# A change to a kernel

A Trainium2 kernel in Tile for eight cores. Each change is traced through the code before it is run; then its result is given, and at the end why.

## The inputs

From the reference program:

~~~python
D_MODEL = 2048
BATCH = 1
SEQ = 512
DEPTH = 1
CTX_LEN = 256
GRID_W = 64
D_MIX = D_MODEL
W_CONV = D_MIX // 2
W_LRU = D_MIX - W_CONV
N_CONV_GROUPS = 16
N_LRU_HEADS = 16
LRU_HEAD_DIM = W_LRU // N_LRU_HEADS
CONV_A_WIDTH = 3
CONV_A_LEFT = 1
CONV_B_WIDTH = 4
CONV_B_LEFT = 2
LRU_C = 8.0
N_DIR = 2
D_IN_PROJ = 4 * W_CONV + 2 * W_LRU
EPS = 1e-6
kernel_name = "hybrid_conv_rglru_parallel_heads_dit"
_drawn_inputs = setup_float32
def setup_float32(seed: int = 0) -> dict:
    key = jax.random.key(0)
    ks = jax.random.split(key, 20)
    f = jnp.float32
    nrm = lambda k, s, sc: jax.random.normal(k, s, f) * sc
    a0 = jax.random.uniform(ks[17], (DEPTH, N_DIR, W_LRU), f, 0.9, 0.999)
    s = a0 ** (1.0 / LRU_C)
    lru_lambda = jnp.log(s) - jnp.log1p(-s)
    return {
        "x": nrm(ks[0], (BATCH, SEQ, D_MODEL), 1.0),
        "c": nrm(ks[1], (BATCH, D_MODEL), 1.0),
        "ctx": nrm(ks[2], (BATCH, CTX_LEN, D_MODEL), 1.0),
        "c_ctx": nrm(ks[3], (D_MODEL,), 1.0),
        "norm_g": 1.0 + nrm(ks[4], (DEPTH, D_MODEL), 0.02),
        "w_ada": nrm(ks[5], (DEPTH, D_MODEL, 3 * D_MODEL), 0.5 * D_MODEL ** -0.5),
        "b_ada": nrm(ks[6], (DEPTH, 3 * D_MODEL), 0.02),
        "w_in": nrm(ks[7], (DEPTH, D_MODEL, D_IN_PROJ), D_MODEL ** -0.5),
        "w_conv_a": nrm(ks[8], (DEPTH, CONV_A_WIDTH, W_CONV), CONV_A_WIDTH ** -0.5),
        "w_conv_b": nrm(ks[9], (DEPTH, CONV_B_WIDTH, W_LRU), CONV_B_WIDTH ** -0.5),
        "b_conv_b": nrm(ks[10], (DEPTH, W_LRU), 0.02),
        "lru_wa": nrm(ks[11], (DEPTH, N_DIR, N_LRU_HEADS, LRU_HEAD_DIM, LRU_HEAD_DIM), LRU_HEAD_DIM ** -0.5),
        "lru_ba": nrm(ks[12], (DEPTH, N_DIR, W_LRU), 0.02),
        "lru_wx": nrm(ks[13], (DEPTH, N_DIR, N_LRU_HEADS, LRU_HEAD_DIM, LRU_HEAD_DIM), LRU_HEAD_DIM ** -0.5),
        "lru_bx": nrm(ks[14], (DEPTH, N_DIR, W_LRU), 0.02),
        "lru_lambda": lru_lambda,
        "w_out": nrm(ks[15], (DEPTH, D_MIX, D_MODEL), D_MIX ** -0.5),
        "final_g": 1.0 + nrm(ks[16], (D_MODEL,), 0.02),
    }
def setup_float32(seed=0):
    import zlib
    import numpy as np
    out = dict(_drawn_inputs(seed))
    spreads = {}
    factors = {'norm_g': 5.216,
     'lru_ba': 200.0,
     'lru_bx': 200.0,
     'final_g': 22.976,
     'ctx': 48.584,
     'c_ctx': 64.0,
     'b_conv_b': 64.0,
     'lru_lambda': 24.328,
     'w_conv_b': 7.345,
     'lru_wa': 8.0,
     'lru_wx': 8.0}
    for name, (base, spread) in spreads.items():
        noise = np.random.default_rng([zlib.crc32(name.encode()), seed]).standard_normal(out[name].shape)
        drawn = base * np.exp(spread * noise) if base else spread * noise
        out[name] = __import__('jax').numpy.asarray(drawn.astype(out[name].dtype))
    for name, factor in factors.items():
        out[name] = (out[name] * factor).astype(out[name].dtype)
    return out
def setup_inputs():
    return {k: jnp.asarray(v).astype(jnp.bfloat16) for k, v in setup_float32(0).items()}
~~~

## The kernel

This version passes the check below. Lines that stand in the diff are not repeated here, as marked.

~~~python
import concourse.bass as bass
from concourse import mybir
from concourse.libnrt import CoreAddress, get_dma_mask_from_physical, logical_to_physical_core_id
from concourse.masks import make_identity
from concourse.replica_groups import get_cc_xor_peer_info
BF = mybir.dt.bfloat16
F32 = mybir.dt.float32
ACT = mybir.ActivationFunctionType
ALU = mybir.AluOpType
ALL = ("core_a", "core_b", "hbm")
COLS = ("hbm", "core_a", "core_b")
GROUPS = [list(range(8))]
EPS = 1e-6
POOL = [mybir.EngineType.Pool]
def input_shard_spec():
    return {
        "x": (None, None, "hbm"),
        "ctx": (None, None, "hbm"),
        "norm_g": (None, COLS),
        "w_in": (None, "hbm", None),
        "w_conv_a": (None, None, ALL),
        "w_conv_b": (None, None, ALL),
        "b_conv_b": (None, ALL),
        "lru_wa": (None, None, ALL, None, None),
        "lru_wx": (None, None, ALL, None, None),
        "lru_ba": (None, None, ALL),
        "lru_bx": (None, None, ALL),
        "lru_lambda": (None, None, ALL),
        "w_out": (None, None, COLS),
        "final_g": (COLS,),
    }
def physical(arm, rank):
    return logical_to_physical_core_id(arm.logical - arm.logical % 8 + rank, arm.node_id_4)
def kernel(tc, ins, outs):
    nc = tc.nc
    out = outs[0]
    with (
        tc.sbuf_pool(name="sb", bufs=1) as sb,
        tc.psum_pool(name="ps", bufs=1) as ps,
        tc.manual_schedule(),
    ):
        V, A, G, T = nc.vector, nc.scalar, nc.gpsimd, nc.tensor
        dma = nc.sync.dma_start
        def after(inst, other):
            tc.add_manual_dep(
                inst.ins, other.ins.name, mybir.DependencyInfo(mybir.DependencyClass.Sync, mybir.DependencyReason.DATA), reason="pace the loads"
            )
            return inst
        xt = [sb.tile([128, 1024], BF, name=f"xt{i}") for i in range(6)]
        crow = sb.tile([128, 2, 16], BF, name="crow")
        def xload(i):
            src = ins["x"][0, 128 * i : 128 * i + 128, :] if i < 4 else ins["ctx"][0, 128 * i - 512 : 128 * i - 384, :]
            return dma(out=xt[i][:], in_=src)
        wssf = sb.tile([128, 16, 2, 129], F32, name="wss")
        wss = wssf[:].bitcast(BF)
        rfinf = wssf[:].rearrange("p k s c -> p (k s) c")
        rfin = rfinf.bitcast(BF)
        rss = sb.tile([128, 6], F32, name="rss")
        allS = sb.tile([128, 8, 4], F32, name="allS")
        allH = sb.tile([128, 8, 4], F32, name="allH")
        rv_ = {s: sb.tile([128, 512], BF, name=f"rv{s}") for s in range(6)}
# ... lines 62 to 78 stand in the diff
        pidT = T.partition_id()
        own = (pidT % 2) * 128
        oth = 128 - own
        colT = (pidT // 2) * 256
        pidV = V.partition_id()
        halfV = pidV % 2
        colV = halfV * 8 + (pidV // 2) * 2
        with tc.collective(
            replica_groups=GROUPS,
# ... lines 88 to 99 stand in the diff
                    cc.remote_dma(dst, src, remote_sem=cc.sems[sem], pid=peer.peer_pid, routing_id=peer.peer_routing_id, dma_engine_mask=peer.peer_dma_mask)
                cc.wait_inc(cc.sems[sem], 16, acquire=[dst])
            def allgather(dst, src, sem):
                inc = cc.remote_dma_broadcast_einops(dst, src, remote_sem=cc.sems[sem], repeat="R p f -> S p R f")
# ... lines 104 to 113 stand in the diff
            vc = sb.tile([128, 259], BF, name="vc")
            G.memset(vl[:], 0.0)
            G.memset(vc[:], 0.0)
            onesp = sb.tile([128, 67], F32, name="onesp")
            G.memset(onesp[:], 0.0)
# ... lines 119 to 191 stand in the diff
            half = lambda t: t[:].rearrange("p (j h) f -> p j h f", h=2)[:, :, bass.ds(halfV, 1), :].rearrange("p j h f -> p j (h f)")
            V.tensor_copy(sown[:], half(allS))
            sq3 = sumsq(3)
            pair_send(rss[:, 0:4], ss[:, 0:4], 0)
            scl = lambda t, k, v: t[:, k // 2, (k % 2) * 2 + v : (k % 2) * 2 + v + 1]
            hT = sb.tile([128, 8, 512], BF, name="hT")
            hT2 = sb.tile([128, 8, 512], BF, name="hT2")
            hTc = sb.tile([128, 8, 256], BF, name="hTc")
            for k in range(8):
                if k % 4 < 2:
# ... lines 202 to 210 stand in the diff
                p = bank(f"p{s}")
                pmm(p, s, off, hT2 if x is None else x, 0, 512, last, **kw)
                return p
# ... lines 214 to 352 stand in the diff
            qs = sb.tile([128, 512], BF, name="qs")
            av = [sb.tile([128, 768], F32, name=f"av{d}") for d in range(2)]
            tau = [sb.tile([128, 768], F32, name=f"tau{d}") for d in range(2)]
            st = [sb.tile([128, 768], BF, name=f"st{d}") for d in range(2)]
            bv = [sb.tile([128, 768], BF, name=f"bv{d}") for d in range(2)]
            ix = [sb.tile([128, 768], BF, name=f"ix{d}") for d in range(2)]
            hv = [sb.tile([128, 768], BF, name=f"hv{d}") for d in range(2)]
            def gates(lat, d):
                lo_x, n = (256, 512) if lat else (0, 256)
                for w in range(2):
                    pg = bank("pg", "A")
# ... lines 364 to 442 stand in the diff
            bg = sb.tile([128, 512], BF, name="bg")
            for t in range(2):
                puo = bank("puo")
                pmm(puo, 2, own, hT2, 256 * t, 256, last=False)
                fold(puo, rv_[2][:, hs(t)], 256)
                pbo = bank("pbo")
                pmm(pbo, 0, own, hT2, 256 * t, 256, last=False)
                fold(pbo, rv_[0][:, hs(t)], 256)
                ct = cu[:, 4 * t : 4 * t + 4, :]
                V.tensor_tensor(ct[:, :, 1:65], r4(puo[:, 0:256]), r4(cs[:, hs(t)]), op=ALU.mult)
                pz = bank("pz")
                for j in range(3):
                    T.matmul(r4(pz[:, 0:256]), dga[:, j, :], ct[:, :, j : j + 64], start=(j == 0), stop=(j == 2))
                V.tensor_mul(bg[:, hs(t)], pbo[:, 0:256], gs[:, hs(t)])
                V.tensor_mul(ya[t][:], pz[:, 0:256], bg[:, hs(t)])
                allgather(yall[0][:, :, hs(t)], ya[t][:], 13 + t)
            osbf = sb.tile([128, 4, 129], F32, name="osb")
            osb = osbf[:].bitcast(BF)
            sqo = sb.tile([128, 256], BF, name="sqo")
            po = [ps.tile([128, 256], F32, name=f"po{i}", tag="A", bufs=4) for i in range(4)]
            def out_b(i):
                T.matmul(po[i][:], ident[:], xt[i][:, bass.ds(colT, 256)], start=True, stop=False)
                for r in range(8):
                    T.matmul(po[i][:], yall[1][:, r, 128 * i : 128 * i + 128], wout[:, 8 + r, :], start=False, stop=False)
            def out_a(i):
                for r in range(8):
                    T.matmul(po[i][:], yall[0][:, r, 128 * i : 128 * i + 128], wout[:, r, :], start=False, stop=(r == 7))
            tot = sb.tile([128, 4], F32, name="tot")
            fin = [sb.tile([128, 8, 256], BF, name=f"fin{i}", tag=f"win{(4, 5, 3, 1)[i]}") for i in range(4)]
            def ship(i):
                A.activation(sqo[:], po[i][:], ACT.Square, accum_out=osbf[:, i, 128:129])
                V.tensor_mul(osb[:, i, 0:256], po[i][:], fgb[:])
                for arm in tc.SwitchCoreId(POOL, n=128):
                    me = arm.logical % 8
                    dst = physical(arm, 0)
                    addr = CoreAddress.from_physical(dst)
                    slot = (me % 2) * 4 + me // 2
                    cc.remote_dma(
                        rfinf[:, 8 * i + slot, :],
                        osbf[:, i, :],
                        remote_sem=cc.sems[15 + i],
                        pid=addr.pnc,
                        routing_id=addr.rid,
                        dma_engine_mask=get_dma_mask_from_physical(physical(arm, me), dst),
                    )
                    if me == 0:
                        total = sum(bin(get_dma_mask_from_physical(physical(arm, r), dst)).count("1") for r in range(8))
                        cc.wait_inc(cc.sems[15 + i], total, acquire=[rfinf[:, 8 * i : 8 * i + 8, :]])
            def finish(i, between=None):
                V.tensor_reduce(
                    tot[:, i : i + 1], rfinf[:, 8 * i : 8 * i + 8, 128:129].rearrange("p a b -> p (a b)"), axis=mybir.AxisListType.X, op=ALU.add
                )
                A.activation(tot[:, i : i + 1], tot[:, i : i + 1], ACT.Sqrt, scale=1.0 / 2048, bias=eps[:])
                if between is not None:
                    ship(between)
                V.reciprocal(tot[:, i : i + 1], tot[:, i : i + 1])
                for e in range(2):
                    V.tensor_scalar_mul(fin[i][:, 4 * e : 4 * e + 4, :], rfin[:, 8 * i + 4 * e : 8 * i + 4 * e + 4, 0:256], tot[:, i : i + 1])
                    dma(out=out[0, 128 * i : 128 * i + 128, 1024 * e : 1024 * e + 1024], in_=fin[i][:, 4 * e : 4 * e + 4, :].rearrange("p a b -> p (a b)"))
            out_b(0)
            out_b(1)
            out_a(0)
            ship(0)
            out_a(1)
            ship(1)
            out_b(2)
            out_a(2)
            finish(0, 2)
            out_b(3)
            out_a(3)
            finish(1, 3)
            finish(2)
            finish(3)
~~~

## The check

Each version is built for the chip and then run in the instruction-level simulator with its race detector on. The run must end, and the outputs must be finite and agree with the reference within bounds. A version can fail by a data race, a semaphore race, a deadlock, NaN or inf, wrong values, a read of memory that it has not written, or a refusal by the build. The simulator fills memory that was never written with NaN and refuses most reads of bytes that still belong to an earlier tile. Tile gives a tile its slot at its first write; tiles of one tag take their slots in the order in which the code first writes them, while other ready work may be reordered; a deadlock over slots is found when the kernel is built. The race detector takes semaphore waits and drains, with what follows from them, as order. Queue order serves between TensorE's matmuls and transposes, except in the row-tile case below; on another engine it does not order a compute instruction's write after an earlier compute instruction's read, whatever the distance. It also counts as data races, when nothing orders them, two engines on one PSUM bank and 32-partition quadrant, reads included; two matmuls from different row tiles of one tiling mode into one bank and quadrant; and two Pool instructions in which different Q7 cores both read or both write the same 16 partitions, the cores being counted from each operand's start partition. A wait on an engine's compute instruction covers its earlier compute instructions. Most reads of SBUF or PSUM bytes last written under another tensor's name are refused, padding included.

## Change 1, to the kernel above

~~~diff
--- before.py
+++ after.py
@@ -62,17 +62,22 @@
         rvc = sb.tile([128, 256], BF, name="rvc")
         rbias = sb.tile([128, 2], F32, name="rbias")
         yall = [sb.tile([128, 8, 512], BF, name="yall0"), sb.tile([128, 8, 512], BF, name="yall1")]
-        G.memset(wssf[:, :, :, 128:129], 0.0)
+        G.memset(wssf[:, :, 0, 128:129], 0.0)
+        prow = sb.tile([52, 128], BF, name="prow")
         xload(0)
         dma(out=crow[:, 0, :], in_=ins["c"][0, :].rearrange("(p k) -> p k", k=16))
-        xload(1)
+        dma(out=prow[2:50, :], in_=ins["b_ada"][0, :].rearrange("(j p) -> j p", p=128))
+        dma(out=prow[50:52, :], in_=ins["lru_lambda"][0])
+        dma(out=prow[0:2, :], in_=ins["norm_g"][0, :].rearrange("(j p) -> j p", p=128))
         dma(out=crow[:, 1, :], in_=ins["c_ctx"][:].rearrange("(p k) -> p k", k=16))
         adav = ins["w_ada"][0, :, :].rearrange("(p k) c -> p k c", k=16)
-        def adaload(eng, col, s, h):
-            return eng.dma_start(out=wss[:, 8 * h : 8 * h + 8, s, 0:256], in_=adav[:, 8 * h : 8 * h + 8, bass.ds(col + 2048 * s, 256)])
+        wgt = sb.tile([128, 16, 256], BF, name="wsc", tag="wgt")
         pidA = A.partition_id()
         colA = (pidA % 2) * 1024 + (pidA // 2) * 256
-        prow = sb.tile([50, 128], BF, name="prow")
+        for h in range(2):
+            A.dma_start(out=wgt[:, 8 * h : 8 * h + 8, :], in_=adav[:, 8 * h : 8 * h + 8, bass.ds(colA + 2048, 256)])
+        for i in range(1, 4):
+            xload(i)
         pid = nc.sync.partition_id()
         jS = pid // 2
         colS = (pid % 2) * 1024 + jS * 256
@@ -88,12 +93,7 @@
             shared_outs=[t[:] for t in (rss, allS, allH, rvc, rbias, *yall, *rv_.values(), wssf)],
             sems=20,
         ) as cc:
-            adaload(A, colA, 1, 0)
-            adaload(A, colA, 1, 1)
-            xload(2)
-            xload(3)
-            A.dma_start(out=prow[0:2, :], in_=ins["norm_g"][0, :].rearrange("(j p) -> j p", p=128))
-            A.dma_start(out=prow[2:50, :], in_=ins["b_ada"][0, :].rearrange("(j p) -> j p", p=128))
+            xload(4)
             def pair_send(dst, src, sem):
                 for arm in tc.SwitchCoreId(POOL, n=128):
                     peer = get_cc_xor_peer_info(arm.logical, 1, node_id_4=arm.node_id_4)
@@ -104,10 +104,12 @@
                 cc.wait_inc(cc.sems[sem], inc, acquire=[dst])
             ident = sb.tile([128, 128], BF, name="ident")
             make_identity(nc, ident[:])
+            ones = sb.tile([128, 128], BF, name="ones")
+            G.memset(ones[:], 1.0)
             eps = sb.tile([128, 1], F32, name="eps")
             G.memset(eps[:], EPS)
-            ones = sb.tile([128, 128], BF, name="ones")
-            G.memset(ones[:], 1.0)
+            mhalf = sb.tile([128, 6], F32, name="mhalf")
+            G.memset(mhalf[:], -0.5)
             wbd = sb.tile([128, 2, 2, 128], BF, name="wbd")
             G.memset(wbd[:], 0.0)
             vl = sb.tile([128, 8, 67], F32, name="vl")
@@ -119,73 +121,79 @@
             G.memset(onesp[:, 2:66], 1.0)
             cu = sb.tile([128, 8, 66], BF, name="cu")
             G.memset(cu[:], 0.0)
+            G.memset(wssf[:, :, 1, :], 0.0)
             junk = sb.tile([128, 1], F32, name="junk")
-            mhalf = sb.tile([128, 6], F32, name="mhalf")
-            G.memset(mhalf[:], -0.5)
             sqa = sb.tile([128, 1024], BF, name="sqa")
             sqv = sb.tile([128, 1024], BF, name="sqv")
             ss = sb.tile([128, 6], F32, name="ss")
             rs = sb.tile([128, 6], F32, name="rs")
-            xh = [sb.tile([128, 1024], BF, name=f"xh{i}") for i in range(2)]
             def sumsq(i):
                 if i % 2 == 0:
                     return A.activation(sqa[:], xt[i][:], ACT.Square, accum_out=ss[:, i : i + 1])
                 return V.scalar_tensor_tensor(sqv[:], xt[i][:], 1.0, xt[i][:], op0=ALU.mult, op1=ALU.mult, accum_out=ss[:, i : i + 1])
             def rstd(lo, hi):
-                G.tensor_tensor(rs[:, lo:hi], ss[:, lo:hi], rss[:, lo:hi], op=ALU.add)
-                G.tensor_scalar(rs[:, lo:hi], rs[:, lo:hi], 1.0 / 2048, EPS, op0=ALU.mult, op1=ALU.add)
+                V.tensor_add(rs[:, lo:hi], ss[:, lo:hi], rss[:, lo:hi])
+                V.tensor_scalar(rs[:, lo:hi], rs[:, lo:hi], 1.0 / 2048, EPS, op0=ALU.mult, op1=ALU.add)
                 G.tensor_tensor(rs[:, lo:hi], rs[:, lo:hi], mhalf[:, lo:hi], op=ALU.pow)
             def bank(name, tag="B"):
                 return ps.tile([128, 512], F32, name=name, tag=tag, bufs=4)
-            warm = bank("warm", "A")
+            warm = bank("warm")
             def spin(n):
                 for _ in range(n):
                     T.matmul(warm[:], ident[:], xt[0][:, 0:512], start=True, stop=True)
             th = sb.tile([128, 2, 16], F32, name="th")
             sc2 = sb.tile([128, 16, 2], BF, name="sc2")
             ch = sb.tile([128, 2, 16], F32, name="ch")
-            A.activation(junk[:], eps[:], ACT.Tanh)
-            sumsq(0)
-            A.activation(th[:], crow[:], ACT.Tanh, scale=0.5)
-            V.tensor_scalar(ch[:], crow[:], 0.5, None, op0=ALU.mult)
-            sumsq(1)
-            for v in range(2):
-                V.scalar_tensor_tensor(sc2[:, :, v], th[:, v, :], 1.0, ch[:, v, :], op0=ALU.add, op1=ALU.mult)
+            prm = sb.tile([128, 4], F32, name="prm")
+            bad = sb.tile([128, 3, 2], F32, name="bad")
+            b1 = sb.tile([128, 2], F32, name="b1")
+            sp = sb.tile([128, 2], F32, name="sp")
+            m4 = sb.tile([128, 2], F32, name="m4")
+            p2 = sb.tile([128, 2], F32, name="p2")
+            ppr = ps.tile([128, 52], BF, name="ppr", tag="B", bufs=4)
+            tpk = [ps.tile([128, 2, 512], BF, name=f"tpk{m}", tag="A", bufs=4) for m in range(4)]
             win = [sb.tile([128, 8, 256], BF, name=f"win{s}", tag=f"win{s}") for s in range(6)]
             wv = ins["w_in"][0, :, :].rearrange("(k p) c -> p k c", p=128)
             def winload(s, k0=0, k1=8):
                 return dma(out=win[s][:, k0:k1, :], in_=wv[:, k0:k1, bass.ds(jS * 256 + 1024 * s, 256)])
-            tpk = [ps.tile([128, 2, 512], BF, name=f"tpk{m}", tag="A", bufs=4) for m in range(4)]
+            ms = sb.tile([128, 2, 2], F32, name="ms")
+            msh = sb.tile([128, 2, 2], F32, name="msh")
+            def ada(w, pa):
+                for j in range(2):
+                    for k in range(16):
+                        last = T.matmul(pa[:, j, :], w[:, k, 128 * j : 128 * j + 128], sc2[:, k, :], start=(k == 0), stop=(k == 15))
+                return last
+            spin(2)
+            T.transpose(ppr[:], prow[:], ident[0:52, 0:52])
+            spin(9)
+            A.activation(junk[:], eps[:], ACT.Softplus)
+            V.tensor_scalar(ch[:], crow[:], 0.5, None, op0=ALU.mult)
+            V.tensor_copy(prm[:, 0:2], ppr[:, 0:2])
+            V.tensor_copy(prm[:, 2:4], ppr[:, 50:52])
+            V.tensor_copy(bad[:], ppr[:, 2:50].rearrange("p (s q) -> p s q", s=3)[:, :, bass.ds(colV, 2)])
+            V.tensor_scalar_add(b1[:], bad[:, 1, :], 1.0)
+            A.activation(sp[:], prm[:, 2:4], ACT.Softplus, scale=-1.0)
+            A.activation(th[:], crow[:], ACT.Tanh, scale=0.5)
+            V.tensor_scalar_mul(m4[:], sp[:], -4.0)
+            V.tensor_scalar_mul(p2[:], sp[:], 2.0)
+            for v in range(2):
+                V.scalar_tensor_tensor(sc2[:, :, v], th[:, v, :], 1.0, ch[:, v, :], op0=ALU.add, op1=ALU.mult)
+            sumsq(0)
+            pa = ps.tile([128, 2, 2], F32, name="pas", tag="B", bufs=4)
+            lastpa = ada(wgt, pa)
+            spin(3)
             def xtrans(i):
                 for k in range(8):
                     T.transpose(tpk[k // 2][:, k % 2, 128 * i : 128 * i + 128], xt[i][:, 128 * k : 128 * k + 128], ident[:])
-            ms = sb.tile([128, 2, 2], F32, name="ms")
-            msh = sb.tile([128, 2, 2], F32, name="msh")
-            def ada(s, pa):
-                for j in range(2):
-                    for k in range(16):
-                        last = T.matmul(pa[j][:], wss[:, k, s, 128 * j : 128 * j + 128], sc2[:, k, :], start=(k == 0), stop=(k == 15))
-                return last
-            ppr = ps.tile([128, 50], BF, name="ppr", tag="B", bufs=4)
-            pa = [ps.tile([128, 2], F32, name=f"pas{j}", tag="B", bufs=4) for j in range(2)]
-            spin(14)
-            xtrans(0)
-            xtrans(1)
-            T.transpose(ppr[:], prow[:], ident[0:50, 0:50])
-            lastpa = ada(1, pa)
-            prm = sb.tile([128, 2], F32, name="prm")
-            bad = sb.tile([128, 3, 2], F32, name="bad")
-            b1 = sb.tile([128, 2], F32, name="b1")
-            V.tensor_copy(prm[:], ppr[:, 0:2])
-            V.tensor_copy(bad[:], ppr[:, 2:50].rearrange("p (s q) -> p s q", s=3)[:, :, bass.ds(colV, 2)])
-            V.tensor_scalar_add(b1[:], bad[:, 1, :], 1.0)
             for j in range(2):
-                V.tensor_scalar(ms[:, j, :], pa[j][:], b1[:, j : j + 1], prm[:, j : j + 1], op0=ALU.add, op1=ALU.mult)
+                V.tensor_scalar(ms[:, j, :], pa[:, j, :], b1[:, j : j + 1], prm[:, j : j + 1], op0=ALU.add, op1=ALU.mult)
             allgather(allS[:], ms[:].rearrange("p a b -> p (a b)"), 10)
             after(winload(4, 0, 4), lastpa)
             winload(4, 4, 8)
-            xtrans(2)
-            xtrans(3)
+            xload(5)
+            for i in range(4):
+                xtrans(i)
+            sumsq(1)
             sumsq(2)
             sown = sb.tile([128, 4, 4], F32, name="sown")
             shown = sb.tile([128, 4, 4], F32, name="shown")
@@ -202,9 +210,9 @@
                     V.tensor_scalar_mul(hT[:, k, :], tpk[k // 2][:, k % 2, :], scl(sown, k, 0))
                 else:
                     A.activation(hT[:, k, :], tpk[k // 2][:, k % 2, :], ACT.Identity, scale=scl(sown, k, 0))
-            def pmm(p, s, off, x, lo, n, last=True, ks=(0, 1, 2, 3, 4, 5, 6, 7)):
+            def pmm(p, s, off, x, lo, n, last=True, ks=(0, 1, 2, 3, 4, 5, 6, 7), first=True):
                 for k in ks:
-                    T.matmul(p[:, 0:n], win[s][:, k, bass.ds(off, 128)], x[:, k, lo : lo + n], start=(k == ks[0]), stop=(k == ks[-1] and last))
+                    T.matmul(p[:, 0:n], win[s][:, k, bass.ds(off, 128)], x[:, k, lo : lo + n], start=(first and k == ks[0]), stop=(k == ks[-1] and last))
             def fold(p, src, n=512):
                 T.matmul(p[:, 0:n], ident[:], src, start=False, stop=True)
             def proj(s, off, x=None, last=True, **kw):
@@ -214,139 +222,149 @@
             sn = {s: sb.tile([128, 512], BF, name=f"sn{s}") for s in range(6)}
             snc = sb.tile([128, 256], BF, name="snc")
             r8 = lambda ap: ap.rearrange("p (a b) -> p a b", a=8)
-            after(winload(5), sq3)
-            xload(4)
-            xload(5)
-            prow2 = sb.tile([14, 128], BF, name="prow2")
+            after(dma(out=wss[:, 0:8, 0, 0:256], in_=adav[:, 0:8, bass.ds(colS, 256)]), sq3)
+            dma(out=wss[:, 8:16, 0, 0:256], in_=adav[:, 8:16, bass.ds(colS, 256)])
+            prow2 = sb.tile([12, 128], BF, name="prow2")
             dma(out=prow2[0:2, :], in_=ins["lru_ba"][0])
             dma(out=prow2[2:4, :], in_=ins["lru_bx"][0])
-            dma(out=prow2[4:6, :], in_=ins["lru_lambda"][0])
-            dma(out=prow2[6:9, :], in_=ins["w_conv_a"][0])
-            dma(out=prow2[9:13, :], in_=ins["w_conv_b"][0])
-            dma(out=prow2[13:14, :], in_=ins["b_conv_b"][:, :])
-            early = (2, 3, 0, 1, 6, 7, 4, 5)
-            pvp = proj(4, oth, hT, ks=early)
-            ev4 = A.activation(sn[4][:], pvp[:], ACT.Identity)
-            rstd(0, 4)
-            dR = sb.tile([128, 4, 128], BF, name="dR")
-            for i in range(4):
-                G.tensor_scalar(dR[:, i, :], ident[:], rs[:, i : i + 1], None, op0=ALU.mult)
-            pair_send(rv_[4][:], sn[4][:], 2)
-            after(adaload(nc.sync, colS, 0, 0), ev4)
-            adaload(nc.sync, colS, 0, 1)
+            dma(out=prow2[4:7, :], in_=ins["w_conv_a"][0])
+            dma(out=prow2[7:11, :], in_=ins["w_conv_b"][0])
+            dma(out=prow2[11:12, :], in_=ins["b_conv_b"][:, :])
+            winload(5)
             for h in range(2):
                 for w, nm in enumerate(("lru_wa", "lru_wx")):
                     dma(out=wbd[64 * h : 64 * h + 64, :, w, 64 * h : 64 * h + 64], in_=ins[nm][0, :, h].rearrange("d i j -> i d j"))
-            winload(3)
-            pvo = proj(4, own, hT, last=False)
-            pR = bank("pR", "A")
-            T.matmul(pR[:], ones[:], dR[:].rearrange("p a b -> p (a b)"), start=True, stop=True)
-            Rb = sb.tile([128, 512], BF, name="Rb")
-            A.activation(Rb[:], pR[:], ACT.Identity)
+            spin(4)
+            pvp = proj(4, oth, hT, ks=(2, 3, 0, 1, 6, 7, 4, 5))
+            rstd(0, 4)
             sumsq(4)
-            for k in range(4):
-                V.tensor_mul(hT2[:, k, :], hT[:, k, :], Rb[:])
-            for k in range(4, 8):
-                G.tensor_mul(hT2[:, k, :], hT[:, k, :], Rb[:])
-            pqp = proj(5, oth, hT)
-            fold(pvo, rv_[4][:])
-            ppr2 = ps.tile([128, 14], BF, name="ppr2", tag="A", bufs=4)
-            T.transpose(ppr2[:], prow2[:], ident[0:14, 0:14])
-            prq = sb.tile([128, 14], F32, name="prq")
-            V.tensor_copy(prq[:], ppr2[:])
-            sp = sb.tile([128, 2], F32, name="sp")
-            A.activation(sp[:], prq[:, 4:6], ACT.Softplus, scale=-1.0)
-            A.activation(junk[:], sp[:, 0:1], ACT.Tanh)
             sumsq(5)
+            ev4 = A.activation(sn[4][:], pvp[:], ACT.Identity)
+            pair_send(rv_[4][:], sn[4][:], 2)
             pair_send(rss[:, 4:6], ss[:, 4:6], 1)
-            A.activation(sn[5][:], pqp[:], ACT.Identity)
-            pair_send(rv_[5][:], sn[5][:], 3)
-            pqo = proj(5, own, hT)
-            pah = [ps.tile([128, 2], F32, name=f"pah{j}", tag="A", bufs=4) for j in range(2)]
-            ada(0, pah)
-            hb = sb.tile([128, 4], F32, name="hb")
-            wb = lambda j: prq[:, 9 + j : 10 + j]
-            acl = sb.tile([128, 8, 64], F32, name="acl")
-            def tap(j):
-                V.scalar_tensor_tensor(acl[:], vl[:, :, j : j + 64], wb(j), acl[:], op0=ALU.mult, op1=ALU.add)
-            V.tensor_tensor(vl[:, :, 2:66], r8(pvo[:]), r8(Rb[:]), op=ALU.mult)
-            V.tensor_scalar_mul(hb[:], prq[:, 0:4], 0.5)
-            V.tensor_scalar(acl[:], vl[:, :, 0:64], wb(0), prq[:, 13:14], op0=ALU.mult, op1=ALU.add)
-            for j in range(2):
-                lastmod = V.tensor_scalar(msh[:, j, :], pah[j][:], bad[:, 0, j : j + 1], None, op0=ALU.add)
-            allgather(allH[:], msh[:].rearrange("p a b -> p (a b)"), 11)
-            after(winload(1), lastmod)
-            rstd(4, 6)
-            tap(1)
-            for i in range(2):
-                V.tensor_scalar_mul(xh[i][:], xt[4 + i][:], rs[:, 4 + i : 5 + i])
-            V.tensor_copy(shown[:], half(allH))
-            shb = sb.tile([128, 8], BF, name="shb")
-            V.tensor_copy(shb[:].rearrange("p (a b) -> p a b", a=4), shown[:, :, 0::2])
-            pbias = ps.tile([128, 2, 2], F32, name="pbias", tag="A", bufs=4)
-            for m in range(2):
-                for g, s in ((0, 4), (1, 5)):
-                    for k in range(8):
-                        T.matmul(pbias[:, m, g : g + 1], win[s][:, k, 128 * m : 128 * m + 128], shb[:, k : k + 1], start=(k == 0), stop=(k == 7))
-            bsb = sb.tile([128, 2, 2], F32, name="bsb")
-            def shift(k):
-                if k in (4, 5):
-                    A.activation(hT2[:, k, :], hT2[:, k, :], ACT.Identity, bias=scl(shown, k, 0))
-                else:
-                    (G if k == 7 else V).tensor_scalar(hT2[:, k, :], hT2[:, k, :], scl(shown, k, 0), None, op0=ALU.add)
-            for k in (4, 5, 0, 1):
-                shift(k)
-            V.tensor_copy(bsb[:, 1, :], pbias[:, bass.ds(1 - halfV, 1), :].rearrange("p a b -> p (a b)"))
-            bcp = V.tensor_copy(bsb[:, 0, :], pbias[:, bass.ds(halfV, 1), :].rearrange("p a b -> p (a b)"))
-            pair_send(rbias[:], bsb[:, 1, :], 4)
-            for k in (7, 2, 3, 6):
-                shift(k)
-            wgt = sb.tile([128, 16, 256], BF, name="wgt")
-            after(dma(out=wgt[:], in_=adav[:, :, bass.ds(colS + 4096, 256)]), bcp)
+            dR = sb.tile([128, 6, 128], BF, name="dR")
+            for i in range(4):
+                V.tensor_scalar_mul(dR[:, i, :], ident[:], rs[:, i : i + 1])
             tpc = [ps.tile([128, 4, 256], BF, name=f"tpc{m}", tag="A", bufs=4) for m in range(2)]
             for i in range(2):
                 for k in range(8):
-                    T.transpose(tpc[k // 4][:, k % 4, 128 * i : 128 * i + 128], xh[i][:, 128 * k : 128 * k + 128], ident[:])
-            tap(2)
-            pgp = proj(3, oth, ks=(0, 4, 1, 2, 5, 3, 6, 7))
+                    T.transpose(tpc[k // 4][:, k % 4, 128 * i : 128 * i + 128], xt[4 + i][:, 128 * k : 128 * k + 128], ident[:])
+            pvo = bank("pvo")
+            pmm(pvo, 4, own, hT, 0, 512, last=False, ks=(0, 1, 2, 3))
+            pR = bank("pR", "A")
+            T.matmul(pR[:], ones[:], dR[:, 0:4, :].rearrange("p a b -> p (a b)"), start=True, stop=True)
+            pmm(pvo, 4, own, hT, 0, 512, last=False, ks=(4, 5, 6, 7), first=False)
             for k in range(4):
-                V.tensor_scalar(hTc[:, k, :], tpc[0][:, k, :], scl(sown, k, 1), scl(shown, k, 1), op0=ALU.mult, op1=ALU.add)
-                A.activation(hTc[:, 4 + k, :], tpc[1][:, k, :], ACT.Identity, scale=scl(sown, 4 + k, 1), bias=scl(shown, 4 + k, 1))
-            tap(3)
-            evg = A.activation(sn[3][:], pgp[:], ACT.Identity)
-            pair_send(rv_[3][:], sn[3][:], 6)
+                V.tensor_scalar_mul(hTc[:, k, :], tpc[0][:, k, :], scl(sown, k, 1))
+                A.activation(hTc[:, 4 + k, :], tpc[1][:, k, :], ACT.Identity, scale=scl(sown, 4 + k, 1))
+            Rb = sb.tile([128, 768], BF, name="Rb")
+            A.activation(Rb[:, 0:512], pR[:], ACT.Identity)
+            rstd(4, 6)
+            for k in range(3):
+                V.tensor_mul(hT2[:, k, :], hT[:, k, :], Rb[:, 0:512])
+            ppr2 = ps.tile([128, 12], BF, name="ppr2", tag="A", bufs=4)
+            T.transpose(ppr2[:], prow2[:], ident[0:12, 0:12])
+            pah = ps.tile([128, 2, 2], F32, name="pah", tag="A", bufs=4)
+            ada(wss[:, :, 0, :], pah)
+            for j in range(2):
+                lastmod = V.tensor_scalar(msh[:, j, :], pah[:, j, :], bad[:, 0, j : j + 1], None, op0=ALU.add)
+            allgather(allH[:], msh[:].rearrange("p a b -> p (a b)"), 11)
+            fold(pvo, rv_[4][:])
+            for i in (4, 5):
+                V.tensor_scalar_mul(dR[:, i, :], ident[:], rs[:, i : i + 1])
+            prq = sb.tile([128, 12], F32, name="prq")
+            V.tensor_copy(prq[:], ppr2[:])
+            pRc = bank("pRc", "A")
+            T.matmul(pRc[:, 0:256], ones[:], dR[:, 4:6, :].rearrange("p a b -> p (a b)"), start=True, stop=True)
+            A.activation(Rb[:, 512:768], pRc[:, 0:256], ACT.Identity)
             pcx = bank("pcx", "A")
             pmm(pcx, 4, oth, hTc, 0, 256)
             A.activation(snc[:], pcx[:, 0:256], ACT.Identity)
             pair_send(rvc[:], snc[:], 5)
+            for k in (6, 7):
+                G.tensor_mul(hT2[:, k, :], hT[:, k, :], Rb[:, 0:512])
             pcv = bank("pcv", "A")
             pmm(pcv, 4, own, hTc, 0, 256)
+            hb = sb.tile([128, 4], F32, name="hb")
+            wah = sb.tile([128, 3], F32, name="wah")
+            wb = lambda j: prq[:, 7 + j : 8 + j]
+            bcv = prq[:, 11:12]
+            acl = sb.tile([128, 8, 64], F32, name="acl")
+            def tap(j):
+                V.scalar_tensor_tensor(acl[:], vl[:, :, j : j + 64], wb(j), acl[:], op0=ALU.mult, op1=ALU.add)
+            for k in (3, 4, 5):
+                V.tensor_mul(hT2[:, k, :], hT[:, k, :], Rb[:, 0:512])
+            V.tensor_tensor(vl[:, :, 2:66], r8(pvo[:]), r8(Rb[:, 0:512]), op=ALU.mult)
+            V.tensor_copy(shown[:], half(allH))
+            shb = sb.tile([128, 8, 2], BF, name="shb")
+            V.tensor_copy(shb[:].rearrange("p a v -> p (a v)"), shown[:].rearrange("p a b -> p (a b)"))
+            def shift(k):
+                if k >= 4:
+                    A.activation(hT2[:, k, :], hT2[:, k, :], ACT.Identity, bias=scl(shown, k, 0))
+                else:
+                    V.tensor_scalar(hT2[:, k, :], hT2[:, k, :], scl(shown, k, 0), None, op0=ALU.add)
+            pbias = ps.tile([128, 2, 2], F32, name="pbias", tag="A", bufs=4)
+            for m in range(2):
+                for k in range(8):
+                    T.matmul(pbias[:, m, :], win[4][:, k, 128 * m : 128 * m + 128], shb[:, k, :], start=(k == 0), stop=(k == 7))
+            bsb = sb.tile([128, 2, 2], F32, name="bsb")
+            for k in (0, 4, 1, 5, 2, 6, 3, 7):
+                shift(k)
+                if k == 1:
+                    V.tensor_copy(bsb[:, 1, :], pbias[:, bass.ds(1 - halfV, 1), :].rearrange("p a b -> p (a b)"))
+                    bcp = V.tensor_copy(bsb[:, 0, :], pbias[:, bass.ds(halfV, 1), :].rearrange("p a b -> p (a b)"))
+            pair_send(rbias[:], bsb[:, 1, :], 4)
+            after(winload(3), bcp)
+            winload(1)
+            wgt = sb.tile([128, 16, 256], BF, name="wgt", tag="wgt")
+            dma(out=wgt[:], in_=adav[:, :, bass.ds(colS + 4096, 256)])
+            winload(2)
+            wout = sb.tile([128, 16, 256], BF, name="wout")
+            wov = ins["w_out"][0, :, :].rearrange("(q p) c -> p q c", p=128)
+            dma(out=wout[:, 8:16, :], in_=wov[:, 8:16, :])
+            winload(0)
+            dma(out=wout[:, 0:8, :], in_=wov[:, 0:8, :])
+            fgb = sb.tile([128, 256], BF, name="fgb")
+            dma(out=fgb[:], in_=ins["final_g"][:].partition_broadcast(128))
             wt = sb.tile([128, 64], F32, name="wt")
             wtj = sb.tile([128, 64], F32, name="wtj")
+            wtc = sb.tile([128, 256], F32, name="wtc")
             dgb = sb.tile([128, 4, 128], BF, name="dgb")
             dga = sb.tile([128, 3, 128], BF, name="dga")
-            wah = sb.tile([128, 3], F32, name="wah")
             G.tensor_scalar(wt[:], onesp[:, 0:64], wb(0), None, op0=ALU.mult)
             for j in range(1, 4):
                 G.tensor_scalar(wtj[:], onesp[:, j : j + 64], wb(j), None, op0=ALU.mult)
                 G.tensor_add(wt[:], wt[:], wtj[:])
             for j in range(4):
-                G.tensor_scalar(dgb[:, j, :], ident[:], wb(j), None, op0=ALU.mult)
-            G.tensor_scalar(wah[:], prq[:, 6:9], 0.5, None, op0=ALU.mult)
-            for j in range(3):
-                G.tensor_scalar(dga[:, j, :], ident[:], wah[:, j : j + 1], None, op0=ALU.mult)
-            m4 = sb.tile([128, 2], F32, name="m4")
-            p2 = sb.tile([128, 2], F32, name="p2")
-            V.tensor_scalar_mul(m4[:], sp[:], -4.0)
-            V.tensor_scalar_mul(p2[:], sp[:], 2.0)
+                A.activation(dgb[:, j, :], ident[:], ACT.Identity, scale=wb(j))
+            G.tensor_scalar(wah[:], prq[:, 4:7], 0.5, None, op0=ALU.mult)
+            pqp = proj(5, oth, ks=(0, 4, 1, 5, 2, 6, 3, 7))
+            A.activation(sn[5][:], pqp[:], ACT.Identity)
+            pair_send(rv_[5][:], sn[5][:], 3)
+            vcf = sb.tile([128, 256], F32, name="vcf")
+            V.tensor_add(vcf[:], pcv[:, 0:256], rvc[:])
+            V.tensor_mul(vc[:, 2:258], vcf[:], Rb[:, 512:768])
+            pcc = bank("pcc", "A")
+            for j in range(4):
+                T.matmul(pcc[:, 0:256], dgb[:, j, :], vc[:, j : j + 256], start=(j == 0), stop=(j == 3))
+            V.tensor_scalar_mul(hb[:], prq[:, 0:4], 0.5)
+            V.tensor_scalar(acl[:], vl[:, :, 0:64], wb(0), bcv, op0=ALU.mult, op1=ALU.add)
+            tap(1)
             btot = sb.tile([128, 2], F32, name="btot")
-            hbq = sb.tile([128, 1], F32, name="hbq")
             xb = sb.tile([128, 1024], BF, name="xb")
             V.tensor_add(btot[:], bsb[:, 0, :], rbias[:])
+            V.tensor_copy(wtc[:], wt[:, 32:33].broadcast_to([128, 256]))
+            V.tensor_copy(wtc[:, 0:32], wt[:, 0:32])
+            V.tensor_copy(wtc[:, 224:256], wt[:, 32:64])
+            V.tensor_scalar(wtc[:], wtc[:], btot[:, 1:2], bcv, op0=ALU.mult, op1=ALU.add)
+            V.tensor_add(xb[:, 0:256], wtc[:], pcc[:, 0:256])
+            A.activation(xb[:, 768:1024], xb[:, 0:256], ACT.Identity)
+            tap(2)
+            tap(3)
             V.scalar_tensor_tensor(
                 r8(xb[:, 256:768]), wt[:].unsqueeze(1).broadcast_to([128, 8, 64]), btot[:, 0:1], acl[:], op0=ALU.mult, op1=ALU.add
             )
-            V.tensor_scalar_mul(hbq[:], btot[:, 1:2], 0.5)
+            pqo = proj(5, own)
             tg = [[sb.tile([128, 768], F32, name=f"tg{d}{w}") for w in range(2)] for d in range(2)]
             qn = sb.tile([128, 512], F32, name="qn")
             tq = sb.tile([128, 512], F32, name="tq")
@@ -364,79 +382,77 @@
                     T.matmul(pg[:, 0:n], wbd[:, d, w, :], xb[:, lo_x : lo_x + n], start=True, stop=True)
                     lo = (256 if d == 0 else 0) if lat else (0 if d == 0 else 512)
                     A.activation(tg[d][w][:, lo : lo + n], pg[:, 0:n], ACT.Tanh, scale=0.5, bias=hb[:, 2 * w + d : 2 * w + d + 1])
-            V.tensor_add(vc[:, 2:258], pcv[:, 0:256], rvc[:])
-            after(winload(2), evg)
+            def decay(d):
+                A.activation(av[d][:], tg[d][0][:], ACT.Exp, scale=m4[:, d : d + 1], bias=m4[:, d : d + 1])
+                A.activation(tau[d][:], tg[d][0][:], ACT.Tanh, scale=p2[:, d : d + 1], bias=p2[:, d : d + 1])
+                V.scalar_tensor_tensor(ix[d][:], tg[d][1][:], 1.0, xb[:, 256 * d : 256 * d + 768], op0=ALU.add, op1=ALU.mult)
+            gates(False, 0)
             gates(True, 0)
+            V.tensor_add(qn[:], pqo[:], rv_[5][:])
+            pgp = bank("pgp")
+            pmm(pgp, 3, oth, hT2, 0, 512, last=False, ks=(0, 1, 2, 3))
+            decay(0)
+            gates(False, 1)
             gates(True, 1)
+            pmm(pgp, 3, oth, hT2, 0, 512, ks=(4, 5, 6, 7), first=False)
+            V.tensor_copy(sn[3][:], pgp[:])
+            pair_send(rv_[3][:], sn[3][:], 6)
+            decay(1)
+            A.activation(tq[:], qn[:], ACT.Tanh, scale=0.5)
             pgo = proj(3, own)
-            pcc = bank("pcc", "A")
-            for j in range(4):
-                T.matmul(pcc[:, 0:256], dgb[:, j, :], vc[:, j : j + 256], start=(j == 0), stop=(j == 3))
-            V.tensor_scalar(xb[:, 0:256], pcc[:, 0:256], prq[:, 13:14], None, op0=ALU.add)
-            V.tensor_copy(xb[:, 768:1024], xb[:, 0:256])
-            V.tensor_add(qn[:], pqo[:], rv_[5][:])
-            V.tensor_mul(qn[:], qn[:], Rb[:])
+            pcp = proj(1, oth)
+            V.scalar_tensor_tensor(qs[:], tq[:], 1.0, qn[:], op0=ALU.add, op1=ALU.mult)
             pgc = ps.tile([128, 2], F32, name="pgc", tag="A", bufs=4)
             for j in range(2):
                 for k in range(16):
                     T.matmul(pgc[:, j : j + 1], wgt[:, k, 128 * j : 128 * j + 128], sc2[:, k, 0:1], start=(k == 0), stop=(k == 15))
-            gates(False, 0)
-            gates(False, 1)
-            wout = sb.tile([128, 16, 256], BF, name="wout")
-            wov = ins["w_out"][0, :, :].rearrange("(q p) c -> p q c", p=128)
-            dma(out=wout[:, 8:16, :], in_=wov[:, 8:16, :])
-            pcp = proj(1, oth)
             gcol = sb.tile([128, 2], F32, name="gcol")
             dg = sb.tile([128, 2, 128], BF, name="dg")
             gtb = sb.tile([128, 256], BF, name="gtb")
             gf = sb.tile([128, 512], F32, name="gf")
             tgg = sb.tile([128, 512], F32, name="tgg")
             gs = sb.tile([128, 512], F32, name="gs")
+            V.tensor_add(gf[:], pgo[:], rv_[3][:])
+            A.activation(tgg[:], gf[:], ACT.Tanh, scale=0.5)
+            V.tensor_copy(sn[1][:], pcp[:])
+            pair_send(rv_[1][:], sn[1][:], 7)
             V.tensor_add(gcol[:], pgc[:], bad[:, 2, :])
             for j in range(2):
                 V.tensor_scalar_mul(dg[:, j, :], ident[:], gcol[:, j : j + 1])
-            V.tensor_add(gf[:], pgo[:], rv_[3][:])
-            A.activation(tq[:], qn[:], ACT.Tanh, scale=0.5, bias=hbq[:])
             for d in range(2):
-                V.scalar_tensor_tensor(ix[d][:], tg[d][1][:], 1.0, xb[:, 256 * d : 256 * d + 768], op0=ALU.add, op1=ALU.mult)
+                A.activation(st[d][:], tau[d][:], ACT.Sqrt, scale=0.0625)
+            pco_ = bank("pco_")
+            pmm(pco_, 1, own, hT2, 0, 512, ks=(0, 1, 2, 3), last=False)
             pgr = ps.tile([128, 256], F32, name="pgr", tag="A", bufs=4)
             T.matmul(pgr[:], ones[:], dg[:].rearrange("p a b -> p (a b)"), start=True, stop=True)
-            A.activation(sn[1][:], pcp[:], ACT.Identity)
-            pair_send(rv_[1][:], sn[1][:], 7)
-            for d in range(2):
-                A.activation(av[d][:], tg[d][0][:], ACT.Exp, scale=m4[:, d : d + 1], bias=m4[:, d : d + 1])
-                A.activation(tau[d][:], tg[d][0][:], ACT.Tanh, scale=p2[:, d : d + 1], bias=p2[:, d : d + 1])
+            pmm(pco_, 1, own, hT2, 0, 512, ks=(4, 5, 6, 7), first=False)
             A.activation(gtb[:], pgr[:], ACT.Identity)
-            A.activation(tgg[:], gf[:], ACT.Tanh, scale=0.5)
-            G.tensor_scalar(tq[:], tq[:], 1.0, None, op0=ALU.add)
-            pco_ = proj(1, own)
-            winload(0)
-            dma(out=wout[:, 0:8, :], in_=wov[:, 0:8, :])
-            fgb = sb.tile([128, 256], BF, name="fgb")
-            dma(out=fgb[:], in_=ins["final_g"][:].partition_broadcast(128))
+            for j in range(3):
+                G.tensor_scalar(dga[:, j, :], ident[:], wah[:, j : j + 1], None, op0=ALU.mult)
             cs = sb.tile([128, 512], BF, name="cs")
-            V.scalar_tensor_tensor(qs[:], qn[:], btot[:, 1:2], tq[:], op0=ALU.add, op1=ALU.mult)
-            V.tensor_add(cs[:], pco_[:], rv_[1][:])
-            V.scalar_tensor_tensor(gs[:], tgg[:], 1.0, gf[:], op0=ALU.add, op1=ALU.mult)
-            pup = proj(2, oth)
-            A.activation(sn[2][:], pup[:], ACT.Identity)
-            pair_send(rv_[2][:], sn[2][:], 8)
-            for d in range(2):
-                A.activation(st[d][:], tau[d][:], ACT.Sqrt, scale=0.0625)
-            for d in range(2):
+            def scan(d):
                 V.tensor_mul(ix[d][:], ix[d][:], st[d][:])
                 V.scalar_tensor_tensor(bv[d][:], av[d][:], 1.0, ix[d][:], op0=ALU.add, op1=ALU.mult)
                 o = slice(None) if d == 0 else slice(None, None, -1)
                 V.tensor_tensor_scan(hv[d][:, o], av[d][:, o], bv[d][:, o], 0.0, op0=ALU.mult, op1=ALU.add)
+            scan(0)
+            pup = proj(2, oth)
+            A.activation(sn[2][:], pup[:], ACT.Identity)
+            pair_send(rv_[2][:], sn[2][:], 8)
+            scan(1)
+            yb = sb.tile([128, 512], BF, name="yb")
+            V.tensor_add(yb[:], hv[0][:, 256:768], hv[1][:, 0:512])
+            V.tensor_mul(yb[:], yb[:], qs[:])
             pbp = proj(0, oth)
             A.activation(sn[0][:], pbp[:], ACT.Identity)
             pair_send(rv_[0][:], sn[0][:], 9)
-            yb = sb.tile([128, 512], BF, name="yb")
-            V.tensor_add(yb[:], hv[0][:, 256:768], hv[1][:, 0:512])
-            V.tensor_mul(yb[:], yb[:], qs[:])
+            for q in range(8, 16):
+                G.tensor_mul(wout[:, q, :], wout[:, q, :], gtb[:])
             allgather(yall[1][:], yb[:], 12)
-            for q in (*range(8, 16), *range(8)):
+            for q in range(8):
                 G.tensor_mul(wout[:, q, :], wout[:, q, :], gtb[:])
+            V.scalar_tensor_tensor(gs[:], tgg[:], 1.0, gf[:], op0=ALU.add, op1=ALU.mult)
+            V.tensor_add(cs[:], pco_[:], rv_[1][:])
             hs = lambda t: slice(256 * t, 256 * t + 256)
             r4 = lambda ap: ap.rearrange("p (a b) -> p a b", a=4)
             ya = [sb.tile([128, 256], BF, name=f"ya{t}") for t in range(2)]
~~~

### Trace

1. The diff, in order.
- Head: the `wssf` memset shrinks to the s=0 column 128. `prow` grows to 52 rows and now also holds `lru_lambda`. A new `wsc` tile under tag "wgt" takes the scale columns of `w_ada`. The loads of `xt`, `prow` and `crow` move.
- Collective head: only `xload(4)` remains; `mhalf` and `ones` move; `G.memset(wssf[:, :, 1, :], 0.0)` is new.
- `rstd`: add and scale go to Vector, pow stays on Pool. `warm` goes to tag B; `xh` is gone.
- Early block: `ppr` [128,52], `sp`/`m4`/`p2` early, `pa` becomes one tile `pas`; `ada` takes a weight view.
- `pmm` gains `first`.
- Middle: `dR` has 6 columns, `Rb` 768; context is normalised after the projection; `pbias` now holds latent and context bias of slice 4; q uses the shifted `hT2`; `prow2` has 12 rows.
- Tail: `decay`, `scan`, split `pgp` and `pco_`, moved loads, and `wout` scaled in two halves.

2. `wssf`: who writes what `finish` reads on every core? It reads bf16 columns 0:256 and fp32 column 128 of all 32 rows (k,s). For s=0, two DMAs fill `wss[:, 0:8, 0, 0:256]` and `wss[:, 8:16, 0, 0:256]`, which is fp32 columns 0..127, and the first memset fills column 128. For s=1, the new memset fills all 129. On cores 1 to 7 the sum is 0, Sqrt with bias `eps` gives 0.001, and the reciprocal is 1000, so all stays finite. On core 0, `acquire=[rfinf[:, 8 * i : 8 * i + 8, :]]` covers each group of 8 slots.

3. Can a remote `ship` write on core 0 meet that memset or the `ada` read? Senders ship after `out_b` and `out_a`, which need core 0's `yb` and `ya`. On core 0, Vector's `dR` reads the `rs` that Pool's pow wrote, and pow stands after the memset; that wait covers earlier Pool work. `dR` then leads through `pR`, `Rb`, `hT2`, the projections and `yb` into the send. The `wss` read by T is waited on by the `msh` operation, which is followed by allgather 11. Every link is a wait, so the order holds.

4. Tag "wgt": `wsc` is loaded by `A.dma_start(out=wgt[:, 8 * h : 8 * h + 8, :]` for h=0,1, all 16 blocks, columns colA+2048, which equals the old `col + 2048 * s` at s=1. Only `ada(wgt, pa)` reads it. The second `wgt` is filled by a DMA over the whole tile before `pgc`. Its slot waits only on matmuls that finished long before in T's order.

5. `ada` into one bank: does j=1's start harm j=0? j is the outer loop, so group j=0 has ended at k=15 when j=1 starts. The Trainium skill's PSUM page says `first_mm` clears bits, not data, so columns 0:2 stay. Does Vector read `pa[:, 0, :]` while T writes j=1 in the same bank? Program order puts both reads after all 32 matmuls, and Tile orders two engines on one bank of a tensor bank-wide. The same holds for `pah`. No collision.

6. Split groups: `pvo` starts at ks[0]=0, T writes `pR` in another tile and so another bank, then ks 4..7 run with `first=False`, then `fold` stops it. `pgp`: k=0 starts, k=3 does not stop, k=4 does not start, k=7 stops. `pco_` is alike, with `pgr` between. Each group has exactly one start, and no other group shares its bank.

7. Slots of tag B, in first-write order: warm s0, ppr s1, pas s2, pvp s3, pvo takes ppr's, pqp pas's, and pqo and pgp take warm's (last used by `spin(4)`) and pvp's. pgo takes pvo's (freed by the `vl` operation), pcp pqp's, pco_ pqo's (freed by `qn`), pup pgp's (freed by the `sn[3]` copy), and pbp pgo's (freed by `gf`). Every freeing line stands earlier.
Tag A: four tpk, then tpc0, tpc1, pR, ppr2; pah takes tpc0's (freed by Vector's `hTc`), pRc tpc1's, pcx pR's, pcv pah's (freed by the `msh` operations), pbias ppr2's (freed by the `prq` copy), pcc pRc's, then eight pg, then pgc and pgr. The freers again precede.

8. Could in-order queues close a cycle? Pool: allgather 10, pair 0, pow 0:4, pair 2, pair 1, pow 4:6, allgather 11, pair 5, muls 6 and 7, pair 4, `wt`, pair 3. Pair 2 needs `sn[4]`, from A after `sumsq(4)`, which needs only `xt[4]`. Pair 1 needs `ss[:, 5]`, from Vector after `rstd(0, 4)`, which needs pair 0. Vector's `rstd(4, 6)` needs pair 1. The `hTc` operations need T's transposes, which need `xt[5]`; `xload(5)` sits behind `winload(4)`, which waits on `lastpa`, which needs `sc2`, `wsc` and nothing later. `shown` needs allgather 11, which needs `pah` and the `wss` loads, paced by `sq3`. `btot` needs pair 4, before `wt`; `wtc` needs `wt`, before pair 3. `winload(3)` waits for `bcp`, whose inputs were loaded earlier on sync. No cycle; all cores run the same order.

9. Rows: `prow` 0:2 norm_g (256 per core), 2:50 b_ada, 50:52 lambda, all 52 written. `prm[:, 2:4]` takes columns 50:52. `prow2` is 2+2+3+4+1=12; `wb(j)` is column 7+j, `bcv` 11, `wah` 4:7, `hb` 0:4 read at 2w+d. The counts 52 and 12 are even; the PSUM page warns of odd counts for 2-byte transposes, and neither is odd.

10. Bias values: `shown` flattens to 2k+v, and `shb[:, k, v]` has the same index, so `pbias[:, m, v]` is slice 4's partial sum over this core's K half. `rbias` adds the peer's half. Latent uses `btot[:, 0:1]`; context uses `btot[:, 1:2]` times `wtc`. `wtc` takes `wt[0:32]` at 0..31, interior `wt[32]` in between, and `wt[32:64]` at 224..255; the 4-tap edge effects lie within two positions, so 32 is ample. For the context, `bcv` is added once, in `wtc`.

11. Normalisation: context is `hTc` = scale times raw, then `(pcv + rvc) * Rb[:, 512:768]`. `ones` by `dR[:, 4:6, :]` gives rs of token t in column 128i+t, matching the `tpc` column order. Every RMS factor is a per-token scalar, so moving it past the projection is exact up to bf16 rounding; latent tokens already carry a bf16 factor. For q, `hT2` is now shifted in all eight k before `pqp`, and `qn = pqo + rv_[5]` without the old `btot` and `Rb`. Consistent: the former factor and bias are inside `hT2`.

12. `hT2` writers: Vector k 0..5, Pool 6 and 7, shift on Vector 0..3 and A 4..7, all before `pqp` in program order with tracked dependencies. Pool operands are SBUF only and start at partition 0, so each Q7 core stays on its partitions. `A.activation(dgb..., scale=wb(j))` uses a [128,1] fp32 pointer, which ACTIVATE takes.

13. Gates: d=0 context fills tg 0:256 and latent 256:768; d=1 latent 0:512 and context 512:768. `decay(d)` follows both for its d, and xb 0:1024 is complete by then. `m4` and `p2` keep factors -4 and 2.

14. Removed names: `xh`, `adaload`, `early`, `hbq` and `evg` have no reader left in the printed lines. `gs`, `cs`, `fgb` and `wout` are written before their uses. Each semaphore index (0 to 14) still has one send and one wait. Space: `xh` frees 4 KiB per partition; `vcf`, `wtc`, `Rb` and `dR` add 3 KiB, and `wsc` shares a slot.

15. Weighing. No fault was found. The riskiest new access is the in-collective memset of `wssf` s=1 against the final remote writes; Vector's wait on Pool's later pow closes it. A residual risk is the extra bf16 rounding of the context rstd. The forecast is a pass.

Verdict before the run: it passes the check (chance of passing: 81 in 100).

### Result

The version passed the check.

## Why change 1 passed

A near version deadlocked:

~~~text
concourse.bass_interp.DeadlockException: Deadlock detected!
Tile tpk3_259 (needed by I-273, InstMatmult from kernel.py::187) is waiting for a slot of tag 'A' of pool 'ps' (bufs=4); all of that tag's slots are held by tpk0_187, tpk1_188, tpk2_189, warm_176.
If the tiles on a line above must be live at the same time, raise bufs= for their tag or give some of them another tag.
Core 0, ins I-274, InstMatmult from kernel.py::187 deadlocked waiting for instruction I-273, InstMatmult from kernel.py::187 to start in instruction I-274
Core 0, ins I-275, InstMatmult from kernel.py::187 deadlocked waiting for instruction I-274, InstMatmult from kernel.py::187 to start in instruction I-275
[cut]
~~~

From that version to this one:

~~~diff
--- before.py
+++ after.py
@@ -63,5 +63,5 @@
         rbias = sb.tile([128, 2], F32, name="rbias")
         yall = [sb.tile([128, 8, 512], BF, name="yall0"), sb.tile([128, 8, 512], BF, name="yall1")]
-        G.memset(wssf[:, :, :, 128:129], 0.0)
+        G.memset(wssf[:, :, 0, 128:129], 0.0)
         prow = sb.tile([52, 128], BF, name="prow")
         xload(0)
@@ -122,4 +122,5 @@
             cu = sb.tile([128, 8, 66], BF, name="cu")
             G.memset(cu[:], 0.0)
+            G.memset(wssf[:, :, 1, :], 0.0)
             junk = sb.tile([128, 1], F32, name="junk")
             sqa = sb.tile([128, 1024], BF, name="sqa")
@@ -137,5 +138,5 @@
             def bank(name, tag="B"):
                 return ps.tile([128, 512], F32, name=name, tag=tag, bufs=4)
-            warm = bank("warm", "A")
+            warm = bank("warm")
             def spin(n):
                 for _ in range(n):
@@ -151,5 +152,5 @@
             p2 = sb.tile([128, 2], F32, name="p2")
             ppr = ps.tile([128, 52], BF, name="ppr", tag="B", bufs=4)
-            tpk = [ps.tile([128, 2, 512], BF, name=f"tpk{m}", tag="A", bufs=4) for m in range(3)]
+            tpk = [ps.tile([128, 2, 512], BF, name=f"tpk{m}", tag="A", bufs=4) for m in range(4)]
             win = [sb.tile([128, 8, 256], BF, name=f"win{s}", tag=f"win{s}") for s in range(6)]
             wv = ins["w_in"][0, :, :].rearrange("(k p) c -> p k c", p=128)
@@ -182,5 +183,4 @@
             lastpa = ada(wgt, pa)
             spin(3)
-            tpk.append(ps.tile([128, 2, 512], BF, name="tpk3", tag="A", bufs=4))
             def xtrans(i):
                 for k in range(8):
~~~

The easiest place to break is the PSUM slots of tag "A". All four `tpk` tiles are live together: `xtrans(0)` writes each one, and none is released before the later `hT` reads. `warm` is also live across the transposes, since `spin(2)`, `spin(9)` and `spin(3)` run before them and `spin(4)` after them. A slot comes back only after the tile's last access.

Here `warm = bank("warm")` puts it in tag "B", so "A" serves exactly four live tiles. "B" holds `warm`, `ppr`, `pas` and `pvp`; `pvo` and later tiles find slots whose last users stand earlier in the code.

The near version had `bank("warm", "A")`. Creating `tpk3` later with `tpk.append` changed nothing, because a slot is taken at the first write. Its message lists `tpk0_187, tpk1_188, tpk2_189, warm_176` as holders while `tpk3_259` waits. `warm` could be released only after `spin(4)`, which is behind that waiting transpose on the same engine. The `wssf` memset lines differ too, but they write SBUF and hold no slot of tag "A". By the code, the near version also left bf16 columns 0:256 of the s=1 rows unwritten for `finish` on cores 1 to 7, a separate fault that this message does not report.

The kernel before the change also had `warm` in "A" beside four `tpk` tiles. Its only printed use, `spin(14)`, stood before `xtrans(0)`, so the slot was free in time. The deciding rule is in the message and the stated check; that `spin(4)` extends the life comes from the code.

On a chip. No chip run of this version is shown, and a pass in the simulator leaves that open.

The trace in hindsight. The forecast was right. Step 7 decided it: it puts "warm s0" in tag B, counts "four tpk" alone at the start of tag A, and names `spin(4)` as the last use of `warm`, which is the separation that the near version lacked. It did not call this the riskiest place; step 15 gave that to the memset of `wssf`. Which physical slot each later tile takes in step 7 is a guess, but each freeing access it names does stand earlier in the code. The pass settles the open doubt of step 15 about the extra bf16 rounding of the context rstd, for these inputs in the simulator.

To carry over. When a change adds a later use of a PSUM scratch tile, recount the tiles of its tag that are live from first write to last access; moving the `tile()` call does not shorten that span.
